# A change to a kernel

A Trainium2 kernel in raw Bass. Each change is traced through the code before it is run; then its result is given, and at the end why.

## The inputs

From the reference program:

~~~python
D_MODEL = 1024
BATCH = 1
SEQ = 128
DEPTH = 2
DEC_BATCH = 1
DEC_SEQ = 256
PAST_LEN = 128
GRID_W = 64
N_HEAD_A = 4
HD_A = 64
DV_A = 2 * HD_A
WIDTH_A = N_HEAD_A * DV_A
N_HEAD_B = 4
DK_B = 128
DV_B = 128
WIDTH_B = N_HEAD_B * DV_B
N_HEAD_C = 8
N_KV_C = 2
HD_C = 64
WIDTH_C = N_HEAD_C * HD_C
N_BRANCH = 3
D_FF = 2816
CHUNK = 64
Q_BLOCK = 128
ROPE_THETA = 10000.0
EPS = 1e-6
COL_SIZES = (
    N_HEAD_A * 2 * HD_A, N_HEAD_A * 2 * HD_A, WIDTH_A,
    N_HEAD_B * DK_B, WIDTH_B, N_HEAD_B * DK_B, N_HEAD_B * DK_B, WIDTH_B,
    WIDTH_C, N_KV_C * HD_C, N_KV_C * HD_C,
    N_BRANCH * D_MODEL,
)
COL_SPLITS = tuple(int(s) for s in np.cumsum(COL_SIZES)[:-1])
D_IN = int(sum(COL_SIZES))
kernel_name = 'hybrid_diffusion_prefix_trunk_step'
_drawn_inputs = setup_inputs
def setup_inputs(seed: int = 0) -> dict:
    key = jax.random.key(seed)
    ks = jax.random.split(key, 32)
    nrm = jax.random.normal
    f32 = jnp.float32
    d = D_MODEL
    return {
        'x_prompt': nrm(ks[0], (BATCH, SEQ, d), f32),
        'x_sample': nrm(ks[1], (DEC_BATCH, DEC_SEQ, d), f32),
        'c': nrm(ks[2], (DEC_BATCH, d), f32),
        'cache_a_k': nrm(ks[3], (DEC_BATCH, DEPTH, PAST_LEN, N_HEAD_A, 2 * HD_A), f32),
        'cache_a_v': nrm(ks[4], (DEC_BATCH, DEPTH, PAST_LEN, N_HEAD_A, DV_A), f32),
        'state_hgrn': nrm(ks[5], (DEC_BATCH, DEPTH, 2, N_HEAD_B, DK_B, DV_B), f32),
        'cache_c_k': nrm(ks[6], (DEC_BATCH, DEPTH, PAST_LEN, N_KV_C, HD_C), f32),
        'cache_c_v': nrm(ks[7], (DEC_BATCH, DEPTH, PAST_LEN, N_KV_C, HD_C), f32),
        'c_ctx': nrm(ks[8], (d,), f32),
        'ada_w': nrm(ks[9], (DEPTH, d, 9 * d), f32) * d ** -0.5,
        'ada_b': 0.02 * nrm(ks[10], (DEPTH, 9 * d), f32),
        'norm_pre': 1.0 + 0.05 * nrm(ks[11], (DEPTH, 3, d), f32),
        'norm_post': 1.0 + 0.05 * nrm(ks[12], (DEPTH, 3, d), f32),
        'ffn_gate': nrm(ks[13], (DEPTH, 2, d, D_FF), f32) * d ** -0.5,
        'ffn_up': nrm(ks[14], (DEPTH, 2, d, D_FF), f32) * d ** -0.5,
        'ffn_down': nrm(ks[15], (DEPTH, 2, D_FF, d), f32) * D_FF ** -0.5,
        'w_in': nrm(ks[16], (DEPTH, d, D_IN), f32) * d ** -0.5,
        'diff_lambda': 0.1 * nrm(ks[17], (DEPTH, 4, HD_A), f32),
        'diff_subln': 1.0 + 0.05 * nrm(ks[18], (DEPTH, DV_A), f32),
        'hgrn_lb': 0.5 * nrm(ks[19], (2, DEPTH, N_HEAD_B * DK_B), f32),
        'hgrn_gnorm': 1.0 + 0.05 * nrm(ks[20], (DEPTH, DV_B), f32),
        'gqa_qnorm': 1.0 + 0.05 * nrm(ks[21], (DEPTH, HD_C), f32),
        'gqa_knorm': 1.0 + 0.05 * nrm(ks[22], (DEPTH, HD_C), f32),
        'w_branch_a': nrm(ks[23], (DEPTH, WIDTH_A, d), f32) * WIDTH_A ** -0.5,
        'w_branch_b': nrm(ks[24], (DEPTH, WIDTH_B, d), f32) * WIDTH_B ** -0.5,
        'w_branch_c': nrm(ks[25], (DEPTH, WIDTH_C, d), f32) * WIDTH_C ** -0.5,
        'w_out': nrm(ks[26], (DEPTH, d, d), f32) * d ** -0.5,
    }
def setup_inputs(seed=0):
    import zlib
    import numpy as np
    out = dict(_drawn_inputs(seed))
    spreads = {}
    factors = {'state_hgrn': 8.0, 'gqa_qnorm': 8.0}
    for name, (base, spread) in spreads.items():
        noise = np.random.default_rng([zlib.crc32(name.encode()), seed]).standard_normal(out[name].shape)
        drawn = base * np.exp(spread * noise) if base else spread * noise
        out[name] = __import__('jax').numpy.asarray(drawn.astype(out[name].dtype))
    for name, factor in factors.items():
        out[name] = (out[name] * factor).astype(out[name].dtype)
    return out
~~~

## The kernel

This version passes the check below. Parts that the changes do not touch are left out, as marked.

~~~python
from collections import namedtuple
from contextlib import ExitStack
import math
import numpy as np
import concourse.bass as bass
from concourse import mybir
D, SEQ, LAT, DEPTH, PAST = 1024, 128, 256, 2, 128
T = SEQ + LAT
NB = T // 128
KT = D // 128
FF = 2816
FT = FF // 128
HA, HB, HC, KVC = 4, 4, 8, 2
# ... lines 14 to 26 left out
C_ID, C_ONE, C_HEAD, C_SWAP, C_LAM, C_DUP, C_COS, C_SIN, C_N = 0, 128, 256, 384, 512, 516, 772, 1028, 1284
Unit = namedtuple("Unit", "kind nk width src dest k0 first last rhs tag n raw raw_turn split split_turn")
class Seen:
    def __init__(self):
        self.n = {}
    def start(self, key, value):
        self.n[key] = value
# ... lines 34 to 36 left out
    def value(self, key, back=0):
        return self.n.get(key, 0) - back
def build(nc, io, out):
# ... lines 40 to 48 left out
    hold, _ = at("hold", [128, 6, 1024], f32, o)
    h_hi, o = at("h_hi", [128, KT, T], f32r, o)
    h_lo, o = at("h_lo", [128, KT, T], f32r, o)
# ... lines 52 to 54 left out
    R = o
    act_hi, o = at("act_hi", [128, FT, T], f32r, R)
    act_lo, R_END = at("act_lo", [128, FT, T], f32r, o)
    x_out, _ = at("x_out", [128, NB, D], f32, R)
# ... lines 59 to 66 left out
    hold_b, _ = at("hold_b", [128, 3, 1024], f32, R + FT * T * 4)
    hold_a, _ = at("hold_a", [128, 4, 1024], f32, R + 4 * T * 4)
# ... lines 69 to 73 left out
    S_IN = R + P_TILES * T * 4
# ... lines 75 to 84 left out
    hold_sq, _ = at("hold_sq", [128, 3, 1024], f32, o - KT * T * 4)
# ... lines 86 to 122 left out
    c_sq, _ = at("c_sq", [128, 5, T], f32, S_IN)
# ... lines 124 to 141 left out
    k_sum, _ = at("k_sum", [128, HB * T], f32, W1)
    scan_b, _ = at("scan_b", [128, HB * T], f32, S_IN)
# ... lines 144 to 155 left out
    con, o = at("con", [128, C_N], f32, o)
# ... lines 157 to 191 left out
    ident, ones = con[:, C_ID:C_ID + 128], con[:, C_ONE:C_ONE + 128]
    head_ones, swap = con[:, C_HEAD:C_HEAD + 128], con[:, C_SWAP:C_SWAP + 128]
    with ExitStack() as ctx:
# ... lines 195 to 200 left out
        MOD = [Ab, S7]
# ... lines 202 to 210 left out
        names = ("const_in table_in mask_in rows_in lam_in_s lam_ready x_in xs_in rows_turned vec_ready c_ready c_zero x_turned x_copied x_ready "
                 "x_sq_ready y_sq_ready g_made c_made y_added c_added first_copied parts_ready x_sum_made cross_ready mg_factor_made spread_ready r_ready sum_ready root_ready norm_ready hh_ready h_ready silu_ready act_ready "
                 "dve_step act_step half_done gate_ready gate_free gated_made mg_hi_ready ada_used ada_copied mod_taken "
# ... lines 214 to 220 left out
        S = {n: sem(n) for n in names}
# ... lines 222 to 245 left out
        def between(units, riders, first=0, rest=0):
# ... lines 247 to 251 left out
        def beside(units, riders, first=0, rest=0):
# ... lines 253 to 309 left out
        for name, units in PHASES.items():
# ... lines 311 to 331 left out
        for name, units in PHASES.items():
# ... lines 333 to 375 left out
        for u in [u for units in PHASES.values() for u in units if u.kind == "ada" and u.last and u.raw >= 0]:
            groups += 1
            MOD_READY[sum(m == u.tag for _, m in MOD_READY), u.tag] = groups
# ... lines 379 to 393 left out
        def _(sp):
# ... lines 395 to 407 left out
            sp.dma_start(con[:, 0:C_DUP], io["consts"][:, 0:C_DUP]).then_inc(S["const_in"], 16)
# ... lines 409 to 420 left out
            sp.dma_start(con[:, C_DUP:], io["consts"][:, C_DUP:]).then_inc(S["table_in"], 16)
# ... lines 422 to 428 left out
        def _(pool):
            seen = Seen()
            def lows(upto):
                for u in W[seen.value("low"):min(upto, len(W))]:
# ... lines 433 to 468 left out
        def _(pe):
            seen = Seen()
            seen.start("act_ready", 1)
            def rows_of(rhs, k):
                if rhs == "mg":
                    return mg[k][0][:, k % 4, :], mg[k][1][:, k % 4, :]
                hi, lo = {"h": (h_hi, h_lo), "act": (act_hi, act_lo)}[rhs] if rhs in ("h", "act") else br[rhs[1]]
# ... lines 476 to 502 left out
            def ada_unit(u):
                pe.wait_ge(loaded[u.raw], 16 * (u.raw_turn + 1 + (RAW <= u.raw < RAW + 16)))
                g = u.n // KT
                if u.first and g >= 2:
                    pe.wait_ge(S["ada_copied"], g - 1)
                w = raw_of(u).rearrange("p (t q c) -> p q t c", q=4, c=32)
                for q in range(4):
                    mm = nc.tensor.matmul(MOD[g % 2][32 * q:32 * q + 32, 0:256].rearrange("p (t c) -> p t c", c=32),
                                          c_col[:, u.k0, :], w[:, q, :, :], start=u.first, stop=u.last, tile_position=(0, 32 * q))
                mm.then_inc(S["ada_used"], 1)
                if u.last:
                    seen.next("group")
            def first_pair(p_):
# ... lines 516 to 519 left out
                        pe.wait_ge(S["first_copied"], 2 * p_ - m)
                    elif m == 0 and u.first:
                        pe.wait_ge(S["x_ready"], KT)
                    dst = (S7, Ab)[m][:, 64 * p_:64 * p_ + 64]
                    w = raw_of(u).rearrange("p (k t q c) -> p k q t c", k=4, t=2, q=4)
                    for k in range(4):
                        for q in range(4):
                            mm = nc.tensor.matmul(dst[32 * q:32 * q + 32, :].rearrange("p (t c) -> p t c", c=32),
                                                  c_col[:, u.k0 + k, :], w[:, k, q, :, :], start=u.first and k == 0,
                                                  stop=u.last and k == 3, tile_position=(0, 32 * q))
                    mm.then_inc(S["ada_used"], 1)
                if p_ == 3:
                    seen.next("group", 2)
            def stream(units, moving=None):
                units = list(units)
                if callable(moving):
                    head = [u for u in units if u.kind == "w"][:4]
                    moving(head)
                    units = [u for u in units if u not in head]
                    moving = None
                n = 0
                for u in units:
                    if u.kind == "ada":
                        ada_unit(u)
                        continue
                    if moving and n < len(moving) - 1:
                        pe.wait_ge(S[moving[0]], moving[1 + n])
                    n += 1
                    pe.wait_ge(lo_ready[u.split], u.split_turn + 1)
                    if u.first:
                        pe.wait_ge(x_free[u.dest], seen.next(("xf", u.dest)))
                    for m in range(2):
                        mm = product(X[u.dest][:, m, 0:T], u, m, u.k0, u.first, u.last)
                        if m == 0 and u.last and u.tag == ("y", 3):
                            mm.then_inc(S["half_done"], 1)
                    mm.then_inc(unit_done[u.split], 1)
            def by_tiles(head, riders=()):
                def part(u, k):
                    if k % 4 == 0:
                        pe.wait_ge(lo_ready[u.split], u.split_turn + 1)
                        if u.first:
                            pe.wait_ge(x_free[u.dest], seen.next(("xf", u.dest)))
                    for m in range(2):
                        mm = product(X[u.dest][:, m, 0:T], u, m, u.k0, k == 0, k == KT - 1, (k % 4,))
                    if k % 4 == 3:
                        mm.then_inc(unit_done[u.split], 1)
                opening = not seen.value("group")
                if opening:
                    for p_ in range(4):
                        if p_ < 3:
                            first_pair(p_ + 1)
                        for k in (2 * p_, 2 * p_ + 1):
                            pe.wait_ge(S["h_ready"], seen.next("h_ready"))
                            part(head[k // 4 * 2], k)
                            part(head[k // 4 * 2 + 1], k)
                    return
                for k in range(KT):
                    pe.wait_ge(S["h_ready"], seen.next("h_ready"))
                    part(head[k // 4 * 2], k)
                    part(head[k // 4 * 2 + 1], k)
                    if k:
                        for u in riders[2 * k - 2:2 * k]:
                            ada_unit(u)
            def tokens(rows):
                return [rows[:, b * 128:b * 128 + 128] for b in range(NB)]
            def token_sums(dst, rows, start, stop):
                for b, r in enumerate(tokens(rows)):
                    mm = nc.tensor.matmul(dst[:, 0:NB], r, pick[:, NB - 1 - b:2 * NB - 1 - b], start=start and b == 0,
                                          stop=stop and b == NB - 1)
                return mm
            def spread(dst, col):
                for b in range(NB):
                    mm = nc.tensor.transpose(dst[:, b * 128:b * 128 + 128], col[:, b:b + 1].broadcast_to([128, 128]), ident)
                mm.then_inc(S["spread_ready"], 1)
            def y_sums(between=()):
                pe.wait_ge(S["y_sq_ready"], seen.next("y_sq_ready", KT))
                pe.wait_ge(S["y_added"], seen.next("y_added", 6))
                token_sums(S5, prod[:, 0, :], True, False)
                for u in between:
                    ada_unit(u)
# ... lines 600 to 618 stand in the diff
                for u in units[7:11]:
                    ada_unit(u)
                pe.wait_ge(S["r_ready"], seen.next("r_ready"))
                spread(SPREAD[1], r_t)
                for u in units[11:2 * KT]:
                    ada_unit(u)
                return lambda head: by_tiles(head, units[2 * KT:])
            def x_sums():
                for k in range(KT):
                    pe.wait_ge(S["x_sq_ready"], seen.next("x_sq_ready"))
                    mm = token_sums(S5, sq[:, k, :], k == 0, k == KT - 1)
                mm.then_inc(S["sum_ready"], 1)
                pe.wait_ge(S["r_ready"], seen.next("r_ready"))
                spread(SPREAD[0], r_t)
            def c_sum(t):
                if t == 0:
                    pe.wait_ge(S["c_sq_ready"], seen.next("c_sq_ready"))
                else:
                    pe.wait_ge(S["c_raw_ready"], 5 * L + t)
                nc.tensor.matmul(S6[:, 0:T], head_ones, c_sq[:, t, :], start=True, stop=True).then_inc(S["c_sum_ready"], 1)
            def a_sums(h0):
                if h0:
                    pe.wait_ge(S["a_ln_ready"], 2 * L + 1)
                for h, d in ((h0, X[1][:, 1, 0:T]), (h0 + 1, S6[:, 0:T])):
                    mm = nc.tensor.matmul(d, ones, a_sq[:, h, :], start=True, stop=True)
                mm.then_inc(S["o_sum_ready"], 1)
            def head_sums():
                pe.wait_ge(S["o_sq_ready"], seen.next("o_sq_ready"))
                for h in range(4):
                    mm = nc.tensor.matmul(X[h // 2][:, h % 2, 0:T], ones, o_sq[:, h, :], start=True, stop=True)
                mm.then_inc(S["o_sum_ready"], 1)
            def turn_tokens(tile0, dests):
                for b, d in dests:
                    for h in range(4):
                        mm = nc.tensor.transpose(d[:, h * 128:h * 128 + 128],
                                                 proj[:, tile0 + h, b * 128:b * 128 + 128], ident)
                return mm
            def swaps(tile0, tiles, xb):
                for t in range(tiles):
                    mm = nc.tensor.matmul(X[xb][:, t // 2, t % 2 * 256:t % 2 * 256 + 256], swap,
                                          proj[:, tile0 + t, SEQ:T], start=True, stop=True)
                mm.then_inc(S["swap_ready"], 1)
            def attention(kind):
                def keys(h, b, c):
                    q = slice(64 * c, 64 * c + 64)
                    if kind == "a":
                        return [(0, proj[q, AK + h, 0:SEQ])] if b == 0 else \
                            [(0, ctx_kT[q, h, :]), (PAST, proj[q, AK + h, SEQ:T])]
                    kd = c_kd[q, h // 2, :]
                    return [(0, kd[:, PAST:PAST + SEQ])] if b == 0 else [(0, kd[:, 0:PAST]), (PAST, kd[:, PAST + SEQ:])]
                def score(n):
                    h, b = STEPS[n]
                    if n >= 2:
                        pe.wait_ge(S["turned_copied"], copied + n - 1)
                    for c in range(2):
                        for at_, k in keys(h, b, c):
                            mm = nc.tensor.matmul(X[n % 2][:, c, at_:at_ + k.shape[-1]],
                                                  proj[64 * c:64 * c + 64, (AQ if kind == "a" else CQ) + h,
                                                       b * 128:b * 128 + 128], k, start=True, stop=True)
                    mm.then_inc(S["scores_ready"], 1)
                def turn(n):
                    h, b = STEPS[n]
                    pe.wait_ge(S["comb_ready"], seen.next("comb_ready"))
                    for c in range(1 if kind == "a" else 2):
                        for kb in range(len(keys_of(b))):
                            src = comb[:, kb * 128:kb * 128 + 128] if kind == "a" else \
                                p[n % 2][:, c, kb * 128:kb * 128 + 128]
                            mm = nc.tensor.transpose(X[n % 2][:, c, kb * 128:kb * 128 + 128], src, ident)
                    mm.then_inc(S["turned_ready"], 1)
                def mix(n):
                    h, b = STEPS[n]
                    pe.wait_ge(S["turned_copied"], seen.next("turned_copied"))
                    if n >= 1:
                        pe.wait_ge(S["out_taken"], seen.next("out_taken"))
                    kbs = keys_of(b)
                    for c in range(1 if kind == "a" else 2):
                        for j, kb in enumerate(kbs):
                            if kind == "a":
                                v = ctx_v[:, h * 128:h * 128 + 128] if kb == 3 else v_nat[:, kb, h * 128:h * 128 + 128]
                            else:
# ... lines 699 to 702 left out
                copied = seen.value("turned_copied")
# ... lines 704 to 721 left out
            def recurrence():
                evicted("p", CQ - 1)
                turn_tokens(BI, [(0, X[0][:, 0, :]), (1, X[0][:, 1, :]), (2, X[1][:, 0, :])]).then_inc(S["nat_ready"], 1)
                pe.wait_ge(S["out_taken"], seen.value("out_taken"))
# ... lines 726 to 747 left out
                pe.wait_ge(S["lev_taken"], seen.value("lev_taken"))
                for d in range(2):
                    pe.wait_ge(S["k_dec_ready"], seen.next("k_dec_ready"))
                    for n in range(8):
                        mm = nc.tensor.transpose(X[0][:, n // 4, n % 4 * 128:n % 4 * 128 + 128],
                                                 k_st[:, n // 2, n % 2 * 128:n % 2 * 128 + 128], ident)
# ... lines 754 to 779 left out
            def mixer():
                pe.wait_ge(S["proj_ready"], seen.next("proj_ready", 6))
                pe.wait_ge(S["table_in"], 16)
                pe.wait_ge(S["ada_copied"], seen.value("group"))
# ... lines 784 to 787 left out
                for h in range(HA):
                    mm = nc.tensor.transpose(S6[:, h * 128:h * 128 + 128], ctx_k[:, h * 128:h * 128 + 128], ident)
# ... lines 790 to 800 left out
                pe.wait_ge(S["out_taken"], seen.value("out_taken"))
                swaps(CQ, 4, 0)
                pe.wait_ge(S["ctx_c_in"], seen.next("ctx_c_in", 32))
                nc.tensor.transpose(X[1][:, 0, 256:384], ctx_ck[:, :], ident)
                swaps(CK, 1, 1)
                for b in range(NB):
                    nc.tensor.transpose(S5[:, b * 128:b * 128 + 128], proj[:, CV, b * 128:b * 128 + 128], ident)
                nc.tensor.transpose(S5[:, 384:512], proj[:, CK, 0:SEQ], ident).then_inc(S["nat_ready"], 1)
# ... lines 809 to 815 left out
                for g in range(KVC):
                    mm = nc.tensor.matmul(X[1][:, g, :], con[:, C_DUP + g * 128:C_DUP + g * 128 + 128], c_kT[:, :],
# ... lines 818 to 834 left out
            for l in range(DEPTH):
                nc.tensor.transpose(S5[:, l * V_ROWS:(l + 1) * V_ROWS], rows[0:V_ROWS, l, :], ident[0:V_ROWS, 0:V_ROWS])
            nc.tensor.transpose(S5[:, 2 * V_ROWS:2 * V_ROWS + M_ROWS], rows[0:M_ROWS, 2, :],
                                ident[0:M_ROWS, 0:M_ROWS]).then_inc(S["rows_turned"], 1)
            pe.wait_ge(S["x_in"], 16)
            for b in range(NB):
# ... lines 841 to 844 left out
                for k in range(KT):
                    bank = (S7, S5)[k // 4][:, :] if b == 2 else X[b][:, k // 4, :]
                    mm = nc.tensor.transpose(bank[:, k % 4 * 128:k % 4 * 128 + 128],
                                             x_rows[:, b, k * 128:k * 128 + 128], ident)
# ... lines 849 to 864 left out
            pe.wait_ge(S["ada_copied"], seen.value("group"))
# ... lines 866 to 868 left out
            for c in range(4):
                pe.wait_ge(S["x_ready"], KT + 2 * c + 2)
                for b in range(NB):
                    for k in (2 * c, 2 * c + 1):
                        mm = nc.tensor.transpose(banks[b][k // 4][:, k % 4 * 128:k % 4 * 128 + 128],
                                                 x[:, k, b * 128:b * 128 + 128], ident)
# ... lines 875 to 877 left out
        def _(act):
            seen = Seen()
            A = nc.scalar.activation
            def highs(upto):
                for u in W[seen.value("high"):min(upto, len(W))]:
# ... lines 883 to 948 left out
            def h_highs(k0, k1):
                for k in range(k0, k1):
                    act.wait_ge(S["norm_ready"], seen.next("norm_ready"))
                    for g, (t0, t1) in enumerate(((0, SEQ), (SEQ, T))):
                        ins = A(h_hi[:, k, t0:t1], sq[:, k, t0:t1], ACT.Identity, bias=mB[:, k, g:g + 1])
# ... lines 954 to 958 left out
            def y_squares(halves_done, cross):
                def squared(u, k):
                    if 2 <= k < 7:
                        act.wait_ge(S["y_added"], 6 * seen.value("y_phases") + k - 1)
# ... lines 963 to 969 left out
                def gated_squared(k):
                    if cross:
                        act.wait_ge(S["g_made"], KT * seen.value("y_phases") + k + 1)
                        if 2 <= k < 7:
                            act.wait_ge(S["c_added"], 6 * seen.value("y_phases") + k - 1)
# ... lines 975 to 1006 left out
            def norm_of_c(n):
                if n == 2:
                    act.wait_ge(S["nat_copied"], seen.value("nat_copied"))
# ... lines 1010 to 1207 left out
        def _(dve):
# ... lines 1209 to 1218 left out
            def ada_take(u):
                g = u.n // KT
                dve.wait_ge(S["ada_used"], u.n + 1)
                V.transpose(ada_t[:, :], MOD[g % 2][:, 0:256]).then_inc(S["ada_copied"], 1)
                dve.wait_ge(S["ada_copied"], g + 1)
# ... lines 1224 to 1311 left out
            def first_pre():
# ... lines 1313 to 1336 left out
                dve.sem_inc(S["ada_copied"], 2)
                dve.sem_inc(S["mod_taken"], 2)
            def low(k):
                dve.wait_ge(S["hh_ready"], seen.next("hh_ready"))
                for g, (t0, t1) in GROUPS:
                    ins = V.scalar_tensor_tensor(h_lo[:, k, t0:t1], sq[:, k, t0:t1], mB[:, k, g:g + 1],
                                                 h_hi[:, k, t0:t1], ADD, SUB)
# ... lines 1344 to 1405 left out
            def y_out(cross):
                def with_x(u, k):
                    dve.wait_ge(S["g_made"], KT * seen.value("y_phases") + k + 1)
# ... lines 1409 to 1420 left out
                def square_added(k):
                    dve.wait_ge(S["y_sq_ready"], KT * seen.value("y_phases") + k + 1)
# ... lines 1423 to 1425 left out
                def gated_square_added(k):
                    if not cross:
                        return
                    dve.wait_ge(S["c_made"], KT * seen.value("y_phases") + k + 1)
# ... lines 1430 to 1459 left out
            def rope(tile0, tiles, xb):
# ... lines 1461 to 1467 left out
                V.tensor_tensor(tt, s, wide(con[:, C_SIN:C_SIN + LAT], tiles), MUL)
                step(V.tensor_tensor(uu, v, wide(con[:, C_COS:C_COS + LAT], tiles), MUL))
# ... lines 1470 to 1562 left out
            def recurrence():
# ... lines 1564 to 1574 left out
                V.tensor_tensor(blocks[:, 0:8, :], X[0][:, :, :].rearrange("p a (b c) -> p (a b) c", c=128),
                                wide(ident, 8), MUL)
                step(V.tensor_tensor(blocks[:, 8:12, :], X[1][:, 0, :].rearrange("p (b c) -> p b c", c=128),
                                     wide(ident, 4), MUL))
# ... lines 1579 to 1715 left out
            V.tensor_tensor(sub_g[:, :], misc[:, M_SUB:M_SUB + DEPTH], con[:, C_LAM + DEPTH:C_LAM + 2 * DEPTH], MUL)
# ... lines 1717 to 1742 left out
            for L in range(DEPTH):
# ... lines 1744 to 1756 left out
                if L == 0:
                    dve.wait_ge(S["c_ready"], 2)
                    step(V.tensor_tensor(neg_lam[:, :], lam_s[:, :, 1], lam_s[:, :, 0], SUB))
                    step(V.tensor_tensor(neg_lam[:, :], neg_lam[:, :], con[:, C_LAM:C_LAM + DEPTH], SUB))
# ... lines 1761 to 1777 left out
def constants():
    con = np.zeros((128, C_N), np.float32)
    eye = np.eye(128, dtype=np.float32)
    con[:, C_ID:C_ID + 128] = eye
    con[:, C_ONE:C_ONE + 128] = 1.0
    i = np.arange(128)
    con[:, C_HEAD:C_HEAD + 128] = i[:, None] // 64 == i[None, :] // 64
    for m in range(128):
        if m % 32 < 16:
            con[m + 16, C_SWAP + m] = -1.0
        else:
            con[m - 16, C_SWAP + m] = 1.0
    for g in range(KVC):
        con[:, C_DUP + 128 * g:C_DUP + 128 * g + 128] = i[:, None] == 64 * g + i[None, :] % 64
# ... lines 1792 to 1794 left out
    con[:, C_COS:C_COS + LAT] = np.cos(ang)
    con[:, C_SIN:C_SIN + LAT] = np.sin(ang)
    for l in range(DEPTH):
        con[:, C_LAM + l] = LAM_INIT[l]
        con[:, C_LAM + DEPTH + l] = 1.0 - LAM_INIT[l]
# ... lines 1800 to 1804 left out
    return con, masks
# ... lines 1806 to 1832 left out
~~~

## The check

Each version is built for the chip and then run in the instruction-level simulator with its race detector on. The run must end, and the outputs must be finite and agree with the reference within bounds. A version can fail by a data race, a semaphore race, a deadlock, NaN or inf, wrong values, a read of memory that it has not written, or a refusal by the build. The simulator fills memory that was never written with NaN and refuses most reads of bytes that still belong to an earlier tile.

## Change 1, to the kernel above

~~~diff
--- before.py
+++ after.py
@@ -600,19 +600,30 @@
                 pe.wait_ge(S["parts_ready"], seen.next("parts_ready"))
                 token_sums(S5, silu[:, 0, :], False, True).then_inc(S["sum_ready"], 1)
             def gap(units):
+                idle_bank = MOD[(units[0].n // KT + 1) % 2]
+                def filler(n=4):
+                    for _ in range(n):
+                        nc.tensor.matmul(idle_bank[:, 256:512], h_lo[:, 0, 0:128], h_hi[:, 0, 0:256], start=True, stop=True)
+                pe.wait_ge(S["ada_copied"], seen.value("group"))
+                filler()
                 for u in units[:2]:
                     ada_unit(u)
                 y_sums(units[2:3])
+                filler()
                 ada_unit(units[3])
                 pe.wait_ge(x_free[0], seen.value(("xf", 0)) + 1)
                 token_sums(X[0][:, 0, 0:NB], y_sum, True, False)
+                filler()
                 ada_unit(units[4])
                 pe.wait_ge(S["r_ready"], seen.next("r_ready"))
                 spread(SPREAD[0], r_t)
+                filler()
                 token_sums(X[0][:, 1, 0:NB], silu[:, 1, :], True, False)
+                filler()
                 ada_unit(units[5])
                 pe.wait_ge(S["parts_ready"], seen.next("parts_ready"))
                 token_sums(X[0][:, 0, 0:NB], part, False, True)
+                filler()
                 ada_unit(units[6])
                 pe.wait_ge(S["c_made"], seen.next("c_made", KT))
                 token_sums(X[0][:, 1, 0:NB], prod[:, 1, :], False, True).then_inc(S["cross_ready"], 1)
~~~

### Trace

1. The one hunk is in `gap(units)` on the PE queue.
   - It names `idle_bank = MOD[(units[0].n // KT + 1) % 2]`, which is `Ab` or `S7`.
   - It adds `pe.wait_ge(S["ada_copied"], seen.value("group"))`.
   - It adds six `filler()` calls of four matmuls each. Each matmul writes `idle_bank[:, 256:512]` and reads `h_lo[:, 0, 0:128]` and `h_hi[:, 0, 0:256]`.
   - The calls fall before units 0, 3 and 4, on both sides of the `silu` token sum, and before unit 6. No semaphore is incremented.

2. Operand legality. The stationary operand is 128 by 128 f32r and the moving operand is 128 by 256 f32r. The output is 128 by 256 fp32, which is 1024 bytes in the upper half of a 2 KiB bank. The shapes are legal and the output stays within one bank.

3. Does the filler disturb accumulation? The Trainium skill's PSUM page says that a starting matmul clears the written-bits of the whole bank in the quadrants it touches. If `units[0].n` is 16, then g = 2: units 0 to 7 accumulate in `MOD[0]` and the filler writes `MOD[1]`. The last filler stands before `units[6]`, so the next group (units 8 to 15, in `MOD[1]`) opens later with `start=u.first`. An aligned start keeps the groups apart; the code that numbers units is left out.

4. Does DVE still read the idle bank? `ada_take` runs `V.transpose(ada_t[:, :], MOD[g % 2][:, 0:256]).then_inc(S["ada_copied"], 1)`. With two groups closed, the new wait asks for 2, and the opening supplies it through `dve.sem_inc(S["ada_copied"], 2)`. Each later closed group adds one. The wait therefore covers the last transpose out of that bank, and that collision is closed.

5. Can the stronger wait hang? `ada_unit` used to require only g - 1 copies, and now g are required. The copy of group g - 1 needs only `ada_used`, which PE has already raised. A hang would need DVE to block on a product of the gap before that take. The placement of takes is left out, so no cycle can be shown.

6. Who owns the bytes of the new operands? `hold, _ = at("hold", [128, 6, 1024], f32, o)` discards its end, and `h_hi, o = at("h_hi", [128, KT, T], f32r, o)` starts at the same `o`. `hold` takes 6 * 4096 = 24576 bytes per partition. `h_hi` takes 8 * 384 * 4 = 12288, and `h_lo` another 12288, for a total of 24576. The overlay is exact.

7. By slot, `h_hi[:, 0, 0:256]` is bytes 0 to 1023, inside `hold` slot 0. `h_lo[:, 0, 0:128]` is bytes 12288 to 12799, the first 512 bytes of slot 3. Both operands therefore lie in staging slots.

8. What goes into those slots? One slot is 1024 floats, the size of the weight that `ada_unit` rearranges as `(t q c)` with 8 * 4 * 32. The printed held buffers number 6 + 3 + 4 + 3 = 16. The extra turn in the ada wait fits semaphores raised once for the opening and again later. The slot mapping and DMA loops are left out, but the slot size points to `hold` being refilled for a gap once h is dead.

9. Is such a load ordered with the filler? The first filler precedes `units[:2]`, and only `ada_unit` executes `pe.wait_ge(loaded[u.raw], ...)`. `ada_copied` is raised by DVE and is not the completion semaphore of a load into `hold`. By the printed lines, the first filler can thus read slots 0 and 3 while their loads are landing. Even if slot 0 serves unit 0, its wait comes after that filler. PE order alone gives nothing against a DMA; the Trainium skill's DMA page makes the full completion semaphore the evidence that data landed.

10. Could ACT or DVE overwrite h meanwhile? The next norm needs the `cross_ready` sum and `spread(SPREAD[1], r_t)`, both after the last filler, so `h_highs` and `low` come later. That side is closed; the filler product itself lands in columns that `ada_take` never reads.

11. Weighing: the most likely first fault is the unordered PE read of `h_hi` and `h_lo` against weight DMAs into the overlaid `hold`. A hang at the stronger wait and damage from a misaligned group rank below it. No wrong value follows directly, since the result is discarded. The forecast is a data race, with the hidden load schedule as the main uncertainty.

Verdict before the run: it fails with a data race (chance of passing: 17 in 100).

### Result

The version read memory that it had not written, or went out of bounds.

~~~text
RuntimeError: Attempt to read data for sbuf tensor h_lo_52 (id: 9) accessed memory that's potentially conflicting with
  - hold_50 (line 47, 
~~~

## Trying a fix

Steps 6 to 9 found the overlay behind this fault. The refused read of `h_lo_52` (id 9) is the filler's stationary operand; `hold_50` is the overlay now holding those bytes. The message breaks off after `line 47`. Both operands need bytes that stay loaded throughout; `con` supplies them.

~~~diff
--- before.py
+++ after.py
@@ -604,5 +604,5 @@
                 def filler(n=4):
                     for _ in range(n):
-                        nc.tensor.matmul(idle_bank[:, 256:512], h_lo[:, 0, 0:128], h_hi[:, 0, 0:256], start=True, stop=True)
+                        nc.tensor.matmul(idle_bank[:, 256:512], ones, con[:, 0:256], start=True, stop=True)
                 pe.wait_ge(S["ada_copied"], seen.value("group"))
                 filler()
~~~

`con` has its own space, its columns read here come in under `const_in`, and PE reads `ident` from it from the opening to the last transposes, so nothing should overwrite it. Both operands are fp32, and the output keeps its shape. Risks remain behind the first fault: a gap whose units do not start on a group boundary would clear an open sum, and a later gap could block on `ada_copied`. Neither shows in printed lines. Chance of passing: 72 in 100.

The patched version passed the check.

The pass bears out that the filler's read of the overlaid `h_lo` and `h_hi` was the fault in the check; the message names only `h_lo`, and the patch removes both reads at once. The patched version was not run on a chip. The patch cures it and keeps every filler call and the stronger wait, giving up only the f32r operands for fp32 constants. That `con` "has its own space" is a guess, since its start and later overlays are left out. Steps 6 to 9 had found the overlay, but step 9 predicted a race.

## Why change 1 failed

The deciding rule comes from the check: most reads under a name of bytes that another tensor holds are refused, this matmul's among them. Even a wait on the load would leave the filler reading weights under the name of h; that the bytes are weights is inferred from step 8, since the loads into `hold` are left out. Before the change, the printed `by_tiles` waited on `h_ready` before each product of h, so that read came after h had been written (the lines that raise `h_ready` are left out). The filler in `gap` has no such wait.

In the printed code nothing uses the product. It goes to columns 256 to 511, and `ada_take` reads `MOD[g % 2][:, 0:256]`. The discarded product would probably be harmless on a chip (not run), but the unit numbering and the other uses of the two banks are partly left out.

The trace in hindsight. Step 9 missed the deciding question. It said the filler "can thus read slots 0 and 3 while their loads are landing" and made the ordering against the DMA the deciding question. Steps 6 to 8 had already found the overlay, the right bytes and the likely reuse as weight staging. They did not ask which name held the bytes at the read: once `hold` is refilled, `h_lo` no longer owns them, whether or not a wait orders the read after the load. Step 11 then ranked the race first, and its forecast of a data race is not what the check reported.

The message does not show whether an unordered access also existed. The patched version lacks that suspected race at these fillers, because they no longer read either tensor. It keeps the stronger `ada_copied` wait and the writes to `idle_bank`, so the hang of step 5 and the group damage of step 3 did not appear in the check. Step 10's claim about when `h_highs` and `low` run leans on unprinted gating and was stated too firmly.

To carry over. When a read of an overlaid buffer is added, as by a dummy matmul, check for each operand which name last wrote its bytes at that moment, as well as whether the read is ordered with the writes. A discarded result does not exempt a read of an overlaid buffer from the checker.
